# A change to a kernel

A Trainium2 kernel in raw Bass. Each change is traced through the code before it is run; then its result is given, and at the end why.

## The inputs

From the reference program:

~~~python
D_MODEL = 1024
BATCH = 1
SEQ = 1024
DEPTH = 2
MIX_WIDTH = D_MODEL
A_WIDTH = MIX_WIDTH // 2
B_WIDTH = MIX_WIDTH - A_WIDTH
A_HEADS = 4
A_V_HEAD = A_WIDTH // A_HEADS
A_QK_HEAD = A_V_HEAD // 2
B_HEAD = 64
B_Q_HEADS = B_WIDTH // B_HEAD
B_KV_HEADS = 2
B_REP = B_Q_HEADS // B_KV_HEADS
GRID_W = 64
ROPE_THETA = 10000.0
NUM_BUCKETS = 32
MAX_DISTANCE = 128
Q_BLOCK = 128
EPS = 1e-6
SPLIT_SIZES = [A_WIDTH, A_WIDTH, A_WIDTH, A_WIDTH,
               B_WIDTH, B_KV_HEADS * B_HEAD, B_KV_HEADS * B_HEAD, B_WIDTH]
IN_COLS = sum(SPLIT_SIZES)
SPLIT_POINTS = [int(v) for v in np.cumsum(SPLIT_SIZES)[:-1]]
D_MIX = D_MODEL
A_WIDTH_2 = D_MIX // 2
A_GROUPS = 8
A_GDIM = A_WIDTH_2 // A_GROUPS
CHUNK = 128
B_HEADS = 8
HEAD_DIM = (D_MIX - A_WIDTH_2) // B_HEADS
B_WIDTH_2 = B_HEADS * HEAD_DIM
IDX_HEADS = 8
IDX_DIM = HEAD_DIM
TOPK_MAX = 256
LN_EPS = 1e-5
ALPHA = (2.0 * DEPTH) ** 0.25
BETA = (8.0 * DEPTH) ** -0.25
D_IN = sum(SPLITS)
_drawn_inputs = setup_inputs
def setup_inputs(seed=0):
    out = dict(first_inputs(seed))
    for name, value in second_inputs(seed + 1).items():
        if name != "x":
            out[name + "_2"] = value
    return out
def setup_inputs(seed=0):
    import zlib
    import numpy as np
    out = dict(_drawn_inputs(seed))
    spreads = {}
    factors = {'q_norm_g': 8.0,
     'k_norm_g': 8.0,
     'v_norm_g_2': 31.692,
     'v_norm_b_2': 29.407,
     'b_spatial_2': 8.0}
    for name, (base, spread) in spreads.items():
        noise = np.random.default_rng([zlib.crc32(name.encode()), seed]).standard_normal(out[name].shape)
        drawn = base * np.exp(spread * noise) if base else spread * noise
        out[name] = __import__('jax').numpy.asarray(drawn.astype(out[name].dtype))
    for name, factor in factors.items():
        out[name] = (out[name] * factor).astype(out[name].dtype)
    return out
~~~

## The kernel

This version passes the check below. Parts that the changes do not touch are left out, as marked.

~~~python
import math
from contextlib import ExitStack
import numpy as np
import concourse.bass as bass
from concourse import mybir
ALU = mybir.AluOpType
ACT = mybir.ActivationFunctionType
F32 = mybir.dt.float32
F32R = mybir.dt.float32r
I32 = mybir.dt.int32
BF16 = mybir.dt.bfloat16
AX = mybir.AxisListType.X
P = 128
BANK = 512
D = 1024
S = 1024
T = S // P
K = D // P
HALF = S // BANK
DEPTH = 2
HD = 64
A_HEADS = 4
B_HEADS = 8
NUM_BUCKETS = 32
NREL = 2 * S - 1
EPS = 1e-6
LN_EPS = 1e-5
THETA = 10000.0
TOPK = 256
# ... lines 30 to 32 left out
def unique(name):
    _named[name] = _named.get(name, 0) + 1
    return name if _named[name] == 1 else f"{name}_{_named[name]}"
# ... lines 36 to 39 left out
        self.block = self.ctx.enter_context(self.nc.Block())
        return self
    def sem(self, name):
        s = self.nc.alloc_semaphore(unique(name))
        self.sems.append(s)
        return s
# ... lines 46 to 53 left out
                def _(sp):
                    for s in used:
                        sp.sem_clear(s)
# ... lines 57 to 60 left out
        self.eng, self.sem, self.n = eng, sem, 0
# ... lines 62 to 66 left out
    rows = S // HD
    row = np.repeat(np.arange(rows, dtype=np.float32), 64)
# ... lines 69 to 92 left out
def build(nc, a, out):
    with ExitStack() as ctx:
        def sb(name, shape, dt=F32, c=ctx):
            return c.enter_context(nc.sbuf_tensor(unique(name), shape, dt))
        ps = ctx.enter_context(nc.psum_tensor("ps", [P, 8, BANK], F32))
        ident = sb("ident", [P, P])
# ... lines 99 to 101 left out
        bias_rows = nc.dram_tensor("bias_rows", [A_HEADS, 2 * S], F32, kind="Internal")
        bias_tiles = nc.dram_tensor("bias_tiles", [A_HEADS * P, 2 * S - P], F32, kind="Internal").ap()
        env = dict(bias_tiles=bias_tiles, ps=ps, ident=ident, ones_mean=ones_mean, nhalf=nhalf, sb=sb, xcur=xcur,
                   bias_rows=bias_rows)
# ... lines 106 to 108 left out
        env.update(cond=sb("cond", [P, K]), rope2=sb("rope2", [P, T, 2, HD]))
# ... lines 110 to 115 left out
            def _(sp):
                sp.dma_start(out, xcur).then_inc(done, 16)
                sp.wait_ge(done, 16)
# ... lines 119 to 122 left out
        rows = c.enter_context(nc.sbuf_tensor("rows", [A_HEADS, 2 * S], F32))
        ps, ident = env["ps"], env["ident"]
# ... lines 125 to 140 left out
            def _(pool):
                nc.gpsimd.memset(ident[:, :], 0.0).then_inc(zeroed, 1)
                nc.gpsimd.memset(env["ones_mean"][:, :], 1.0 / P)
                nc.gpsimd.memset(env["nhalf"][:, :], -0.5)
                pool.wait_ge(zeroed, 1)
                nc.gpsimd.affine_select(out=ident[:, :], in_=ident[:, :], compare_op=ALU.not_equal, fill=1.0,
                                        base=0, pattern=[[-1, P]], channel_multiplier=1)
            @ph.block.tensor
            def _(pe):
                pe.wait_ge(loaded, 32)
                for n in range(4):
                    nc.tensor.matmul(ps[0:A_HEADS, n, :], relb[:, :], onehot[:, n * BANK:(n + 1) * BANK],
                                     start=True, stop=True).then_inc(mult, 1)
            @ph.block.vector
            def _(dve):
                for n in range(4):
                    dve.wait_ge(mult, n + 1)
                    nc.vector.tensor_copy(rows[:, n * BANK:(n + 1) * BANK], ps[0:A_HEADS, n, :]).then_inc(copied, 1)
def norm_phase(nc, env, gain_cols, bias_cols, hh, hl, centred, eps):
    ps, ident, nhalf = env["ps"], env["ident"], env["nhalf"]
    with ExitStack() as c:
        def sb(name, shape, dt=F32):
            return c.enter_context(nc.sbuf_tensor(unique(name), shape, dt))
# ... lines 164 to 167 left out
        st = sb("n_st", [P, T, 2, 6])
# ... lines 169 to 171 left out
        with Phase(nc) as ph:
# ... lines 173 to 177 left out
            Q = T // 2
            @ph.block.sync
            def _(sp):
                for t in range(T):
                    sp.dma_start(xt[:, t, :], env["xcur"][t * P:(t + 1) * P, :]).then_inc(x_in[t], 16)
            @ph.block.gpsimd
            def _(pool):
                for h in range(2):
                    pool.wait_ge(var_ready, h + 1)
                    nc.gpsimd.tensor_tensor(rstd[:, h * Q:(h + 1) * Q], var[:, h * Q:(h + 1) * Q],
                                            nhalf[:, 0:1].broadcast_to([P, Q]), ALU.pow).then_inc(rstd_ready, 1)
# ... lines 189 to 249 left out
def project_phase(nc, env, src_h, src_l, groups, split_src=None, vector_work=None):
    ps = env["ps"]
# ... lines 252 to 255 left out
        def sb(name, shape, dt=F32):
            return c.enter_context(nc.sbuf_tensor(unique(name), shape, dt))
# ... lines 258 to 263 left out
        for g, (_, n, kind, _) in enumerate(groups):
# ... lines 265 to 287 left out
            def _(sp):
                for ch in range(C):
                    g, k = divmod(ch, K)
                    if ch >= R:
                        sp.wait_ge(lo_done, ch - R + 1)
                    w, n = groups[g][0], groups[g][1]
                    sp.dma_start(raw[:, ch % R, 0:n], w(k)).then_inc(w_in[ch % R], 16)
# ... lines 295 to 415 left out
def rope_phase(nc, env, items, cos_sin, gain_rows, eps, interleaved=True):
    normed = gain_rows is not None
    split = "(n two)" if interleaved else "(two n)"
    with ExitStack() as c:
        def sb(name, shape, dt=F32):
            return c.enter_context(nc.sbuf_tensor(unique(name), shape, dt))
# ... lines 422 to 435 left out
            def _(act):
                for u, (t, j) in enumerate(units if normed else []):
                    n = items[j][1] * HD
                    if u >= 2:
                        act.wait_ge(summed, u - 1)
                    nc.scalar.activation(sq[:, u % 2, 0:n], items[j][0][:, t, 0:n], ACT.Square).then_inc(squared, 1)
            @ph.block.gpsimd
            def _(pool):
                if normed:
                    pool.wait_ge(summed, len(units) + 1)
                    nc.gpsimd.tensor_tensor(rstd[:, :, :].rearrange("p t h -> p (t h)"),
                                            ss[:, :, :].rearrange("p t h -> p (t h)"),
                                            env["nhalf"][:, 0:1].broadcast_to([P, T * nh]), ALU.pow).then_inc(powed, 1)
# ... lines 449 to 491 left out
def attend_phase(nc, env, tag, stacks, heads, values, dv, maps, bias=None, load_bias=None, causal=False,
                 finish=None):
    ps, ident = env["ps"], env["ident"]
    Z = len(stacks)
    QB = 4
    NSB = len(heads) * 2
    keys = lambda qb: (qb + 1) * P if causal else S
    tiles = lambda s: QB * (s + 1) if causal else T
# ... lines 500 to 503 left out
    with ExitStack() as c:
        def sb(name, shape, dt=F32):
            return c.enter_context(nc.sbuf_tensor(unique(tag + name), shape, dt))
        pr = sb("prob", [P, 2, maps, S])
        at = sb("attn", [P, 2, QB, S])
        stg = at[:, 0, 0:3, :].rearrange("p z (t c) -> p z t c", c=2 * HD)
        SLOTS = 4 if merged else 2
        ath = sb("attn_t_hi", [P, SLOTS, BANK], F32R)
        atl = sb("attn_t_lo", [P, SLOTS, BANK], F32R)
        nm = sb("neg_max", [P, 2, 2])
        sums = sb("sums", [P, 2, 2])
        rr = sb("recip", [P, 2, 2])
# ... lines 516 to 518 left out
        with Phase(nc) as ph:
# ... lines 520 to 535 left out
            def halves(z):
                v = stg[:, z % 3, :, :].rearrange("p t (two d) -> p t two d", two=2)
                return v
# ... lines 539 to 541 left out
            def _(sp):
                if load_bias is not None:
                    load_bias(sp).then_inc(bias_in, 16)
# ... lines 545 to 556 left out
            def query_tile(b):
                return QB * (b // QB % 2) + b % QB
# ... lines 559 to 633 left out
            def _(dve):
# ... lines 635 to 713 left out
                def finish_dve_a(n):
# ... lines 715 to 725 left out
                    else:
                        dve.wait_ge(mean_done, n + 1)
                        nc.vector.tensor_scalar(var4[:, :], ps[:, 7, 0:QB], finish["eps"], None,
                                                ALU.add).then_inc(var_done, 1)
                def finish_dve_b(n):
# ... lines 731 to 734 left out
                    ins.then_inc(diag_done, 1)
# ... lines 736 to 744 left out
            def _(pool):
                if not merged:
                    for n in range(NSB):
                        pool.wait_ge(var_done, n + 1)
                        nc.gpsimd.tensor_tensor(var4[:, :], var4[:, :], env["nhalf"][:, 0:1].broadcast_to([P, QB]),
                                                ALU.pow).then_inc(pow_done, 1)
            @ph.block.tensor
            def _(pe):
                for z, (_, _, kind) in enumerate(stacks):
# ... lines 754 to 760 left out
                    for t in range(T):
                        mm = nc.tensor.transpose(ps[:, 2 * (z % 4) + t // 4, (t % 4) * P:(t % 4 + 1) * P],
                                                 stg[:, z % 3, t, :], ident[:, :])
                    mm.then_inc(turned, 1)
                pe.wait_ge(ev_act, Z)
                pe.wait_ge(ev_dve, Z)
                pe.wait_ge(v_lo, 1)
                free = exped if bias is None else shifted
                def turn(n, j):
                    kk = first_tile[n] + j
                    pe.wait_ge(at_done, QB * (n + 1))
                    if kk >= 2:
                        pe.wait_ge(tl_done, kk - 1)
                    for i in range(tile_cols(n, j), QB):
                        mm = nc.tensor.transpose(ps[:, 4 + kk % 2, i * P:(i + 1) * P],
                                                 at[:, n % 2, i, j * P:(j + 1) * P], ident[:, :])
                    mm.then_inc(t_done, 1)
                def product(n, j):
                    kk = first_tile[n] + j
                    lo = tile_cols(n, j) * P
                    pe.wait_ge(tl_done, kk + 1)
                    if j == 0 and merged and n >= 2:
                        pe.wait_ge(tail_done, n - 1)
                    if j == 0 and not merged and n >= 1:
                        pe.wait_ge(o_read, n)
# ... lines 786 to 790 left out
                    for e, (lhs, rhs) in enumerate(terms):
                        mm = nc.tensor.matmul(ps[:, 6 + (n % 2 if merged else 0), lo:], lhs, rhs, start=(j == 0 and e == 0),
                                              stop=(j == sb_tiles[n] - 1 and e == len(terms) - 1))
                    mm.then_inc(pv_done, 1)
                def scores(b):
                    qb = query_tile(b)
                    kn = keys(qb)
                    for m in range(maps):
# ... lines 799 to 802 left out
                        for k0 in range(0, kn, BANK):
# ... lines 804 to 807 left out
                            mm = nc.tensor.matmul(o, lhs, kll[:, k0:k0 + w], start=False, stop=True)
                        mm.then_inc(sc_done, 1)
                def run(g):
                    n, i = divmod(g, QB)
                    if g == 0:
                        scores(0)
                    if i == 0 and g + 1 < NB:
                        scores(g + 1)
                    for sbk, j in tiles_of(g):
                        turn(sbk, j)
                    if i > 0 and merged and g + 1 < NB:
                        scores(g + 1)
                    for sbk, j in tiles_of(g - 1):
                        product(sbk, j)
                    if i > 0 and not merged and g + 1 < NB:
                        scores(g + 1)
                    if not merged and i == 2 and 0 <= n - 2 < NSB:
                        pe.wait_ge(o_sq_done, n - 1)
                        if n >= 3:
                            pe.wait_ge(tail_done, n - 2)
                        for q in range(QB):
                            mm = nc.tensor.matmul(ps[:, 7, q:q + 1], osq[:, q * P:(q + 1) * P],
                                                  env["ones_mean"][:, 0:1], start=True, stop=True)
                        mm.then_inc(mean_done, 1)
                    if not merged and i == 3 and 0 <= n - 2 < NSB:
                        pe.wait_ge(diag_done, n - 1)
# ... lines 834 to 839 stand in the diff
            return c.enter_context(nc.sbuf_tensor(unique(name), shape, dt))
        xt = sb("f_x", [P, T, D])
        sq = sb("f_sq", [P, 2, D])
        ss = sb("f_ss", [P, T])
        rstd = sb("f_rstd", [P, T])
        with Phase(nc) as ph:
            x_in = ph.sems_of("x_in", T)
            squared, var_done, pow_done, own, row_done, stored, gain_in = [ph.sem(n) for n in (
# ... lines 848 to 858 left out
            def _(act):
                for t in range(T):
                    if t >= 2:
                        act.wait_ge(squared, t - 1)
                    nc.scalar.activation(sq[:, t % 2, :], y[:, t, :], ACT.Square,
                                         accum_out=ss[:, t:t + 1]).then_inc(squared, 1)
            @ph.block.gpsimd
            def _(pool):
                pool.wait_ge(var_done, 1)
                nc.gpsimd.tensor_tensor(rstd[:, :], ss[:, :], env["nhalf"][:, 0:1].broadcast_to([P, T]), ALU.pow).then_inc(pow_done, 1)
            @ph.block.vector
            def _(dve):
# ... lines 871 to 873 left out
                nc.vector.tensor_scalar(ss[:, :], ss[:, :], 1.0 / D, eps, ALU.mult, ALU.add).then_inc(var_done, 1)
                dve.wait_ge(pow_done, 1)
                for t in range(T):
# ... lines 877 to 879 left out
                    nc.vector.tensor_tensor(xt[:, t, :], xt[:, t, :], y[:, t, :], ALU.add).then_inc(row_done, 1)
def first_layer(nc, a, env, l):
    with ExitStack() as outer:
        def sb(name, shape, dt=F32, c=outer):
            return c.enter_context(nc.sbuf_tensor(unique(name), shape, dt))
# ... lines 885 to 892 left out
        with Phase(nc) as ph:
            loaded, own, dot, exped = [ph.sem(n) for n in ("loaded", "own", "dot", "exped")]
            def row(name):
                return a[name][l].rearrange("(o n) -> o n", o=1)
            @ph.block.sync
            def _(sp):
# ... lines 899 to 904 left out
                sp.dma_start(consts[:, :], bcast_rows(row("layer_constants"))).then_inc(loaded, 16)
                sp.dma_start(qk_gain[:, 0, :], bcast_rows(row("q_norm_g"))).then_inc(loaded, 16)
                sp.dma_start(qk_gain[:, 1, :], bcast_rows(row("k_norm_g"))).then_inc(loaded, 16)
            @ph.block.scalar
            def _(act):
                act.wait_ge(dot, 1)
                nc.scalar.activation(small[:, 2:4], small[:, 0:2], ACT.Exp).then_inc(exped, 1)
            @ph.block.vector
            def _(dve):
# ... lines 914 to 917 left out
                nc.vector.reduce_sum(small[:, 0:2], lam_sc[:, :, :], AX).then_inc(dot, 1)
                dve.wait_ge(exped, 1)
# ... lines 920 to 922 left out
        with ExitStack() as hs:
            hh = hs.enter_context(nc.sbuf_tensor(unique("hh"), [P, K, S], F32R, side="right"))
            hl = hs.enter_context(nc.sbuf_tensor(unique("hl"), [P, K, S], F32R, side="right"))
            norm_phase(nc, env, g_cols, None, hh, hl, False, EPS)
            y = sb("y1", [P, K, S])
            inner = outer.enter_context(ExitStack())
            bq = sb("bq", [P, T, 512], c=inner)
            bkv = sb("bkv", [P, T, 256], c=inner)
# ... lines 931 to 944 left out
        with ExitStack() as hs:
            st = sb("a_stack", [P, 6, S], F32R, c=hs)
            vv = sb("a_values", [P, 2, T, P], F32R, c=hs)
            bias_t = sb("a_bias", [P, 2 * S - P], c=hs)
            with nc.Fori(0, A_HEADS) as h:
                stacks, head = [], []
                for m in range(2):
                    col = bass.ds(h * P + m * HD, HD)
                    q, k_hi, k_lo = st[:, 3 * m, :], st[:, 3 * m + 1, :], st[:, 3 * m + 2, :]
                    stacks += [(aq[:, :, col], q, "hl"), (ak[:, :, col], k_hi, "hh"), (ak[:, :, col], k_lo, "ll")]
                    head.append((q, k_hi, k_lo))
                def load_bias(sp):
                    return sp.dma_start(bias_t[:, :], env["bias_tiles"][bass.ds(h * P, P), :])
                attend_phase(nc, env, "a_", stacks, [head],
                             (av[:, :, bass.ds(h * P, P)], vv[:, 0, :, :], vv[:, 1, :, :]), P, 2,
                             bias=lambda qb: bias_t[:, (T - 1 - qb) * P:(T - 1 - qb) * P + S],
                             load_bias=load_bias,
                             finish=dict(neg_lam=neg_lam, eps=EPS, gain=g_sub[:, 1:2],
                                         y=lambda _, s: y[:, bass.ds(h, 1), s * BANK:(s + 1) * BANK].rearrange(
                                             "p o n -> p (o n)")))
        qs.close()
        cs = sb("cos_sin_t", [P, T, 2, HD], c=inner)
        with Phase(nc) as ph:
            loaded = ph.sem("loaded")
            @ph.block.sync
            def _(sp):
                for e in range(2):
# ... lines 972 to 990 stand in the diff
            yh = sb("yh", [P, K, S], F32R, c=os_)
            yl = sb("yl", [P, K, S], F32R, c=os_)
            def w(c0, n):
                return lambda k: a["w_out"][l, k * P:(k + 1) * P, c0:c0 + n]
            project_phase(nc, env, yh, yl, [
                (w(0, 512), 512, "tok", lambda t: yo[:, t, 0:512]),
                (w(512, 512), 512, "tok", lambda t: yo[:, t, 512:1024])], split_src=y)
        gain = sb("post_gain", [P, D])
        residual_phase(nc, env, yo, gain, EPS, a["post_norm_g"][l].rearrange("(o n) -> o n", o=1))
def positions_phase(nc, a, env):
# ... lines 1001 to 1006 left out
    H = HD // 2
    with ExitStack() as c:
        def sb(name, shape, dt=F32):
            return c.enter_context(nc.sbuf_tensor(unique(name), shape, dt))
        pi = sb("pos_int", [P, T], I32)
# ... lines 1012 to 1019 left out
        with Phase(nc) as ph:
            loaded, own, reduced, waved = [ph.sem(n) for n in ("loaded", "own", "reduced", "waved")]
            @ph.block.sync
            def _(sp):
                with nc.allow_non_contiguous_dma(reason="rows to columns"):
                    sp.dma_start(pi[:, :], a["positions_2"].rearrange("o (t p) -> p (o t)", p=P)).then_inc(loaded, 16)
                    sp.dma_start(cin[:, :], a["c_2"].rearrange("o (k p) -> p (o k)", p=P)).then_inc(loaded, 16)
                sp.dma_start(freq[:, :], bcast_rows(a["inv_freq"])).then_inc(loaded, 16)
            @ph.block.scalar
            def _(act):
                act.wait_ge(loaded, 48)
                nc.scalar.activation(cth[:, :], cin[:, :], ACT.Tanh, scale=0.5).then_inc(waved, 1)
                for e in range(2):
                    act.wait_ge(reduced, e + 1)
                    nc.scalar.activation(trig[:, e, :, :], red[:, e, :, :], ACT.Sin).then_inc(waved, 1)
# ... lines 1035 to 1058 left out
def modulation_phase(nc, a, env, l, shift, scale, gate):
    ps, ident = env["ps"], env["ident"]
    G = 3 * D // BANK
    with ExitStack() as c:
        def sb(name, shape, dt=F32):
            return c.enter_context(nc.sbuf_tensor(unique(name), shape, dt))
# ... lines 1065 to 1068 left out
        with Phase(nc) as ph:
            w_in = ph.sems_of("ada_in", 4)
            b_in, cond_done, summed, added, turned = [ph.sem(n) for n in
                                                      ("b_in", "cond_done", "summed", "added", "turned")]
            @ph.block.sync
            def _(sp):
                for k in range(K):
                    if k >= 4:
                        sp.wait_ge(summed, k - 3)
                    sp.dma_start(wa[:, k % 4, :], a["w_ada_2"][l, k * P:(k + 1) * P, :]).then_inc(w_in[k % 4], 16)
                sp.dma_start(ba[:, :], bcast_rows(a["b_ada_2"][l].rearrange("(o n) -> o n", o=1))).then_inc(b_in, 16)
            @ph.block.tensor
            def _(pe):
                pe.wait_ge(cond_done, 1)
                for k in range(K):
# ... lines 1084 to 1087 left out
                    mm.then_inc(summed, 1)
                pe.wait_ge(added, G)
                for q in range(4):
# ... lines 1091 to 1093 left out
                    mm.then_inc(turned, 1)
# ... lines 1095 to 1111 left out
def select_keys(nc, dve, own, masks, mask_at, work, picks, tallies):
    FIRST = TOPK // P
    NB = T - FIRST
    KEEP, PREFIX, TRIAL = 0, 1, 2
    COUNT, SIGN, NEED = 0, 1, 2
    sides = [(FIRST, FIRST + 2, FIRST + 5), (FIRST + 1, FIRST + 3, FIRST + 4)]
    order = [qb for side in sides for qb in side]
# ... lines 1119 to 1123 left out
    def scores(qb):
        return masks[:, mask_at(qb):mask_at(qb + 1)]
# ... lines 1126 to 1135 left out
    turn = [0]
# ... lines 1137 to 1188 left out
    for qb in order:
# ... lines 1190 to 1193 left out
    for qb in order:
        n = (qb + 1) * P
        equal, rank = work[:, 0, 0:n], work[:, 1, 0:n]
# ... lines 1197 to 1206 left out
def index_phase(nc, env, q_idx, k_idx, q_st, masks, mask_at):
    ps, ident = env["ps"], env["ident"]
    FIRST = TOPK // P
    LOW = -3.0e38
    Z = B_HEADS + 2
    with ExitStack() as c:
        def sb(name, shape, dt=F32):
            return c.enter_context(nc.sbuf_tensor(unique(name), shape, dt))
        room = sb("i_room", [P, 3, S])
        stg = room[:, 0:3, :].rearrange("p z (t c) -> p z t c", c=2 * HD)
# ... lines 1217 to 1226 left out
            def halves(z):
                return stg[:, z % 3, :, :].rearrange("p t (two d) -> p t two d", two=2)
            def source(z):
                return k_idx[:, :, 0:HD] if z < 2 else q_idx[:, :, (z - 2) * HD:(z - 1) * HD]
            def twice(z):
                return source(z).unsqueeze(2).broadcast_to([P, T, 2, HD])
# ... lines 1233 to 1324 left out
def spatial_phase(nc, a, env, l, v, u_t, y):
    ps, ident = env["ps"], env["ident"]
    W = 512
    G = 8
    with ExitStack() as c:
        def sb(name, shape, dt=F32):
            return c.enter_context(nc.sbuf_tensor(unique(name), shape, dt))
# ... lines 1332 to 1335 left out
        st = sb("s_st", [P, T, 6])
# ... lines 1337 to 1339 left out
        with Phase(nc) as ph:
# ... lines 1341 to 1345 left out
            def _(sp):
                sp.dma_start(ws[:, :, :], a["w_spatial_2"][l].rearrange("g t s -> t g s")).then_inc(loaded, 16)
                sp.dma_start(bs[:, :, :].rearrange("p g t -> p (g t)"),
                             bcast_rows(a["b_spatial_2"][l].rearrange("(o g) t -> o (g t)", o=1))).then_inc(loaded, 16)
                for e, name in enumerate(("v_norm_g_2", "v_norm_b_2")):
                    sp.dma_start(gb[:, e, :], bcast_rows(a[name][l].rearrange("(o n) -> o n", o=1))).then_inc(loaded, 16)
            @ph.block.scalar
            def _(act):
                for b in range(2):
                    act.wait_ge(turned, b + 1)
                    nc.scalar.activation(wt[:, 4 * b:4 * b + 4, :].rearrange("p g t -> p (g t)"), ps[:, b, :],
                                         ACT.Copy).then_inc(copied, 1)
# ... lines 1358 to 1366 left out
            def _(dve):
# ... lines 1368 to 1379 left out
                for n, (p, h) in enumerate(units):
                    dve.wait_ge(mixed, n + 1)
                    for e in range(2):
                        rows = slice(e * HD, (e + 1) * HD)
                        bias = bs[rows, 2 * p + e, :].unsqueeze(1).broadcast_to([HD, 4, P])
                        nc.vector.tensor_tensor(
                            tmp[rows, n % 2, :].rearrange("p (c t) -> p c t", t=P),
                            ps[rows, 2 + 2 * (n % 3) + e, :].rearrange("p (c t) -> p c t", t=P), bias,
                            ALU.add).then_inc(taken, 1)
# ... lines 1389 to 1394 left out
            def _(pe):
                pe.wait_ge(loaded, 64)
                for b in range(2):
                    for j in range(4):
                        mm = nc.tensor.transpose(ps[:, b, j * P:(j + 1) * P], ws[:, 4 * b + j, :], ident[:, :])
                    mm.then_inc(turned, 1)
                pe.wait_ge(masked, 1)
                pe.wait_ge(normed, T)
                for n, (p, h) in enumerate(units):
# ... lines 1404 to 1410 left out
                    mm.then_inc(mixed, 1)
def close_phase(nc, a, env, l, y, gate):
    with ExitStack() as c:
        def sb(name, shape, dt=F32):
            return c.enter_context(nc.sbuf_tensor(unique(name), shape, dt))
        xt = sb("c_x", [P, T, D])
        gb = sb("c_gain", [P, 2, D])
        st = sb("c_st", [P, T, 2, 6])
        mv = sb("c_mv", [P, T, 2])
        var = sb("c_var", [P, T])
        with Phase(nc) as ph:
            x_in = ph.sems_of("x_in", T)
            gain_in, own, var_done, pow_done, row_done, stored = [ph.sem(n) for n in (
# ... lines 1424 to 1435 left out
            def _(pool):
                pool.wait_ge(var_done, 1)
                nc.gpsimd.tensor_tensor(var[:, :], var[:, :], env["nhalf"][:, 0:1].broadcast_to([P, T]),
                                        ALU.pow).then_inc(pow_done, 1)
            @ph.block.vector
            def _(dve):
# ... lines 1442 to 1449 left out
                nc.vector.tensor_scalar(var[:, :], mv[:, :, 1], LN_EPS, None, ALU.add).then_inc(var_done, 1)
                dve.wait_ge(gain_in, 32)
                dve.wait_ge(pow_done, 1)
                for t in range(T):
# ... lines 1454 to 1456 left out
                    nc.vector.tensor_tensor(y[:, t, :], y[:, t, :], gb[:, 1, :], ALU.add).then_inc(row_done, 1)
def second_layer(nc, a, env, l):
    with ExitStack() as outer:
        def sb(name, shape, dt=F32, c=outer):
            return c.enter_context(nc.sbuf_tensor(unique(name), shape, dt))
        gate = sb("gate2", [P, D])
        shift = sb("shift", [P, K])
        scale = sb("scale", [P, K])
        modulation_phase(nc, a, env, l, shift, scale, gate)
        def mask_at(qb):
            return P * qb * (qb + 1) // 2
        with ExitStack() as hs:
            hh = hs.enter_context(nc.sbuf_tensor(unique("hh"), [P, K, S], F32R, side="right"))
            hl = hs.enter_context(nc.sbuf_tensor(unique("hl"), [P, K, S], F32R, side="right"))
            norm_phase(nc, env, scale, shift, hh, hl, True, LN_EPS)
            y_at = nc.sbuf_base
            y = sb("y2", [P, K, S])
            q_st = nc.alloc_sbuf_tensor_at(unique("i_queries"), [P, B_HEADS, S], F32R, offset=-(-y_at // 32) * 32)
            inner = outer.enter_context(ExitStack())
            q = sb("q2", [P, T, 512], c=inner)
            kv = sb("kv2", [P, T, 2 * HD], c=inner)
            masks = sb("masks", [P, mask_at(T)], c=inner)
            def w(c0, n):
                return lambda k: a["w_in_2"][l, k * P:(k + 1) * P, c0:c0 + n]
            with ExitStack() as xs:
                q_idx = sb("q_idx", [P, T, 512], c=xs)
                k_idx = sb("k_idx", [P, T, HD + B_HEADS], c=xs)
                project_phase(nc, env, hh, hl, [
                    (w(2688, 512), 512, "tok", lambda t: q_idx[:, t, :]),
# ... lines 1486 to 1496 stand in the diff
                (w(512, 512), 512, "tok", lambda t: v[:, t, :]),
                (w(0, 512), 512, "feat", lambda f, h: u_t[:, f, h * BANK:(h + 1) * BANK]),
                (w(1536, 512), 512, "tok", lambda t: q[:, t, :]),
                (w(2048, 128), 128, "tok", lambda t: kv[:, t, :])],
# ... lines 1501 to 1519 stand in the diff
            yh = sb("yh", [P, K, S], F32R, c=os_)
            yl = sb("yl", [P, K, S], F32R, c=os_)
            def w(c0, n):
                return lambda k: a["w_out_2"][l, k * P:(k + 1) * P, c0:c0 + n]
            project_phase(nc, env, yh, yl, [
                (w(0, 512), 512, "tok", lambda t: yo[:, t, 0:512]),
                (w(512, 512), 512, "tok", lambda t: yo[:, t, 512:1024])], split_src=y)
# ... lines 1527 to 1551 left out
~~~

## The check

Each version is built for the chip and then run in the instruction-level simulator with its race detector on. The run must end, and the outputs must be finite and agree with the reference within bounds. A version can fail by a data race, a semaphore race, a deadlock, NaN or inf, wrong values, a read of memory that it has not written, or a refusal by the build. The simulator fills memory that was never written with NaN and refuses most reads of bytes that still belong to an earlier tile.

## Change 1, to the kernel above

~~~diff
--- before.py
+++ after.py
@@ -834,6 +834,314 @@
                         nc.tensor.matmul(ps[:, 7, :], env["ones_mean"][:, :], osq[:, :], start=True,
                                          stop=True).then_inc(spread, 1)
                 blocks(run)
+def heads_phase(nc, env, tag, groups, heads, y_of, bias=None):
+    causal = bias is not None
+    ps, ident = env["ps"], env["ident"]
+    QB, RING, SLOTS, NS = 4, 10, 4, 4
+    H = len(heads)
+    NB, NSB = T * H, 2 * H
+    group = [gi for _, gi in heads]
+    first_of = {gi: group.index(gi) for gi in range(len(groups))}
+    def query_tile(g):
+        return g % T
+    def keys(g):
+        return (query_tile(g) + 1) * P if causal else S
+    def tiles(n):
+        return QB * (n % 2 + 1) if causal else T
+    def tile_lo(n, j):
+        return max(0, j - QB * (n % 2)) * P if causal else 0
+    stacks = []
+    for h, (_, gi) in enumerate(heads):
+        lead = -4 if h == 0 else T * (h - 1) + 1
+        if first_of[gi] == h:
+            stacks.append((("k", gi, "hh"), lead))
+            stacks.append((("k", gi, "ll"), lead + 1))
+            lead += 2
+        stacks.append((("q", h, "hl"), lead))
+    Z = len(stacks)
+    START = -5
+    END = NB + 11
+    plan = {g: [] for g in range(START, END + 1)}
+    for z, (_, at) in enumerate(stacks):
+        plan[at].append(("stack", z, 0))
+        plan[at if at < 0 else at + 1].append(("stack", z, 1))
+    for n in range(NSB):
+        per = tiles(n) // QB
+        for j in range(tiles(n)):
+            plan[QB * n + 5 + j // per].append(("attn", n, j))
+    order = [e for g in range(START, END + 1) for e in plan[g]]
+    number = {e: i for i, e in enumerate(order)}
+    attn = [e for e in order if e[0] == "attn"]
+    rank = {e: i for i, e in enumerate(attn)}
+    moved = {}
+    for side in range(2):
+        for i, e in enumerate([e for e in order if e[0] == "stack" and e[2] == side]):
+            moved[e] = i + 1
+    hi_rank, lo_rank = {}, {}
+    for z, ((_, _, kind), _) in enumerate(stacks):
+        if kind in ("hh", "hl"):
+            hi_rank[z] = len(hi_rank) + 1
+        if kind in ("ll", "hl"):
+            lo_rank[z] = len(lo_rank) + 1
+    staged_at = {}
+    for z, (_, at) in enumerate(stacks):
+        staged_at.setdefault(at - 1, []).append(z)
+    last_tile = [number["attn", n, tiles(n) - 1] + 1 for n in range(NSB)]
+    last_rank = [rank["attn", n, tiles(n) - 1] + 1 for n in range(NSB)]
+    with ExitStack() as c:
+        def sb(name, shape, dt=F32):
+            return c.enter_context(nc.sbuf_tensor(unique(tag + name), shape, dt))
+        stk = sb("stack", [P, Z, S], F32R)
+        vv = sb("values", [P, len(groups), T, P], F32R)
+        pr = sb("prob", [P, RING, S])
+        stg = sb("stage", [P, 3, T, 2 * HD])
+        ath = sb("attn_t_hi", [P, SLOTS, BANK], F32R)
+        atl = sb("attn_t_lo", [P, SLOTS, BANK], F32R)
+        nm = sb("neg_max", [P, NS])
+        sums = sb("sums", [P, NS])
+        rr = sb("recip", [P, NS])
+        o_hi = sb("o_hi", [P, BANK])
+        o_lo = sb("o_lo", [P, BANK])
+        where = {}
+        for z, ((what, i, kind), _) in enumerate(stacks):
+            where[what, i, kind] = stk[:, z, :]
+        with Phase(nc) as ph:
+            (stg_hi, stg_lo, turned, stk_act, stk_dve, v_hi, v_lo, scored, shifted, exped, recip, normed, th_done,
+             tl_done, pv_done, o_read, o_sum, y_done) = [ph.sem(tag + n) for n in (
+                 "stg_hi", "stg_lo", "turned", "stk_act", "stk_dve", "v_hi", "v_lo", "scored", "shifted", "exped",
+                 "recip", "normed", "th_done", "tl_done", "pv_done", "o_read", "o_sum", "y_done")]
+            def source(z):
+                what, i, _ = stacks[z][0]
+                return groups[i][0] if what == "k" else heads[i][0]
+            def halves(z):
+                return stg[:, z % 3, :, :].rearrange("p t (two d) -> p t two d", two=2)
+            def twice(z):
+                return source(z).unsqueeze(2).broadcast_to([P, T, 2, HD])
+            def bank(e):
+                return 4 + number[e] % 3
+            def score_view(g):
+                pair = 2 * (g % 2)
+                kn = keys(g)
+                if kn > BANK:
+                    return ps[:, pair:pair + 2, 0:kn // 2]
+                return ps[:, pair, 0:kn]
+            def row_view(row, g):
+                kn = keys(g)
+                return row.rearrange("p (b n) -> p b n", b=2) if kn > BANK else row
+            def prob(g):
+                return pr[:, g % RING, 0:keys(g)]
+            def prob_free(eng, g):
+                if g >= RING:
+                    eng.wait_ge(turned, last_tile[(g - RING) // QB])
+            @ph.block.scalar
+            def _(act):
+                def stage(z):
+                    kind = stacks[z][0][2]
+                    if kind == "ll":
+                        return
+                    if z >= 3:
+                        act.wait_ge(turned, number["stack", z - 3, 1] + 1)
+                    if kind == "hh":
+                        ins = nc.scalar.activation(halves(z).bitcast(F32R), twice(z), ACT.Copy)
+                    else:
+                        ins = nc.scalar.activation(halves(z)[:, :, 0, :].bitcast(F32R), source(z), ACT.Copy,
+                                                   scale=HD ** -0.5)
+                    ins.then_inc(stg_hi, 1)
+                def take(e):
+                    if e[0] == "stack":
+                        if e[2] == 0:
+                            act.wait_ge(turned, number[e] + 1)
+                            nc.scalar.activation(stk[:, e[1], 0:BANK], ps[:, bank(e), :], ACT.Copy).then_inc(stk_act, 1)
+                        return
+                    kk, lo = rank[e], tile_lo(e[1], e[2])
+                    act.wait_ge(turned, number[e] + 1)
+                    if kk >= SLOTS:
+                        act.wait_ge(pv_done, kk - SLOTS + 1)
+                    nc.scalar.activation(ath[:, kk % SLOTS, lo:], ps[:, bank(e), lo:], ACT.Copy).then_inc(th_done, 1)
+                def close(n):
+                    rows = slice((n // 2 % 2) * HD, (n // 2 % 2 + 1) * HD)
+                    act.wait_ge(pv_done, last_rank[n])
+                    if n >= 1:
+                        act.wait_ge(o_sum, n)
+                    nc.scalar.activation(o_hi[rows, :], ps[0:HD, 7, :], ACT.Copy).then_inc(o_read, 1)
+                    if n >= 1:
+                        act.wait_ge(y_done, n)
+                    nc.scalar.activation(o_lo[rows, :], ps[HD:2 * HD, 7, :], ACT.Copy).then_inc(o_read, 1)
+                def exponent(g):
+                    act.wait_ge(shifted, g + 1)
+                    if g >= NS:
+                        act.wait_ge(recip, g - NS + 1)
+                    if causal:
+                        src, sign = prob(g), -1.0
+                    else:
+                        prob_free(act, g)
+                        src, sign = row_view_flat(g), 1.0
+                    nc.scalar.activation(prob(g), src, ACT.Exp, bias=nm[:, g % NS:g % NS + 1], scale=sign,
+                                         accum_out=sums[:, g % NS:g % NS + 1]).then_inc(exped, 1)
+                def row_view_flat(g):
+                    pair = 2 * (g % 2)
+                    return ps[:, pair:pair + 2, :].rearrange("p b n -> p (b n)")
+                for g in range(START, END + 1):
+                    for e in plan.get(g - 1, []):
+                        take(e)
+                    n = (g - 10) // QB
+                    if (g - 10) % QB == 0 and 0 <= n < NSB:
+                        close(n)
+                    if 0 <= g < NB:
+                        exponent(g)
+                    for z in staged_at.get(g, []):
+                        stage(z)
+                    if 1 <= g <= len(groups):
+                        nc.scalar.activation(vv[:, g - 1, :, 0:HD], groups[g - 1][1], ACT.Copy).then_inc(v_hi, 1)
+            @ph.block.vector
+            def _(dve):
+                def stage(z):
+                    kind = stacks[z][0][2]
+                    if kind == "hl":
+                        dve.wait_ge(stg_hi, hi_rank[z])
+                        nc.vector.scalar_tensor_tensor(halves(z)[:, :, 1, :], source(z), HD ** -0.5,
+                                                       halves(z)[:, :, 0, :], ALU.mult,
+                                                       ALU.subtract).then_inc(stg_lo, 1)
+                    elif kind == "ll":
+                        if z >= 3:
+                            dve.wait_ge(turned, number["stack", z - 3, 1] + 1)
+                        dve.wait_ge(stg_hi, hi_rank[z - 1])
+                        nc.vector.tensor_tensor(halves(z), twice(z), halves(z - 1), ALU.subtract).then_inc(stg_lo, 1)
+                def take(e):
+                    if e[0] == "stack":
+                        if e[2] == 1:
+                            dve.wait_ge(turned, number[e] + 1)
+                            nc.vector.tensor_copy(stk[:, e[1], BANK:], ps[:, bank(e), :]).then_inc(stk_dve, 1)
+                        return
+                    kk, lo = rank[e], tile_lo(e[1], e[2])
+                    dve.wait_ge(th_done, kk + 1)
+                    if kk >= SLOTS:
+                        dve.wait_ge(pv_done, kk - SLOTS + 1)
+                    nc.vector.tensor_tensor(atl[:, kk % SLOTS, lo:], ps[:, bank(e), lo:],
+                                            ath[:, kk % SLOTS, lo:].bitcast(F32), ALU.subtract).then_inc(tl_done, 1)
+                def shift(g):
+                    dve.wait_ge(scored, g + 1)
+                    if g >= NS:
+                        dve.wait_ge(exped, g - NS + 1)
+                    out = nm[:, g % NS:g % NS + 1]
+                    if causal:
+                        prob_free(dve, g)
+                        nc.vector.tensor_tensor_reduce(out=row_view(prob(g), g), in0=score_view(g),
+                                                       in1=row_view(bias(query_tile(g)), g), scale=-1.0,
+                                                       scalar=3.0e38, op0=ALU.add, op1=ALU.min,
+                                                       accum_out=out).then_inc(shifted, 1)
+                    else:
+                        pair = 2 * (g % 2)
+                        nc.vector.tensor_reduce(out, ps[:, pair:pair + 2, :].rearrange("p b n -> p (b n)"), AX,
+                                                ALU.max, negate=True).then_inc(shifted, 1)
+                def invert(g):
+                    dve.wait_ge(exped, g + 1)
+                    if g >= NS:
+                        dve.wait_ge(normed, g - NS + 1)
+                    nc.vector.reciprocal(rr[:, g % NS:g % NS + 1], sums[:, g % NS:g % NS + 1]).then_inc(recip, 1)
+                for g in range(START, END + 1):
+                    if 0 <= g < NB:
+                        shift(g)
+                    if 1 <= g <= NB:
+                        invert(g - 1)
+                    for e in plan.get(g - 1, []):
+                        take(e)
+                    for z in staged_at.get(g, []):
+                        stage(z)
+                    if 1 <= g <= len(groups):
+                        dve.wait_ge(v_hi, g)
+                        nc.vector.tensor_tensor(vv[:, g - 1, :, HD:], groups[g - 1][1],
+                                                vv[:, g - 1, :, 0:HD].bitcast(F32), ALU.subtract).then_inc(v_lo, 1)
+            @ph.block.gpsimd
+            def _(pool):
+                def close(n):
+                    h = n // 2
+                    rows = slice((h % 2) * HD, (h % 2 + 1) * HD)
+                    pool.wait_ge(o_read, 2 * n + 2)
+                    pool.wait_ge(normed, min(QB * n + 10, NB))
+                    nc.gpsimd.tensor_tensor(o_lo[rows, :], o_lo[rows, :], o_hi[rows, :], ALU.add).then_inc(o_sum, 1)
+                    pool.wait_ge(o_sum, n + 1)
+                    y = y_of(h, n % 2)
+                    nc.gpsimd.tensor_tensor(y, y, o_lo[rows, :], ALU.mult).then_inc(y_done, 1)
+                    pool.wait_ge(y_done, n + 1)
+                for g in range(START, END + 1):
+                    if 1 <= g <= NB:
+                        b = g - 1
+                        pool.wait_ge(recip, b + 1)
+                        nc.gpsimd.tensor_scalar(prob(b), prob(b), rr[:, b % NS:b % NS + 1], 0.5, ALU.mult,
+                                                ALU.mult).then_inc(normed, 1)
+                    n = (g - 10) // QB
+                    if (g - 10) % QB == 0 and 0 <= n < NSB:
+                        close(n)
+            @ph.block.tensor
+            def _(pe):
+                def bank_free(e):
+                    i = number[e]
+                    if i < 3:
+                        return
+                    before = order[i - 3]
+                    if before[0] == "stack":
+                        pe.wait_ge(stk_dve if before[2] else stk_act, moved[before])
+                    else:
+                        pe.wait_ge(tl_done, rank[before] + 1)
+                def turn(e):
+                    bank_free(e)
+                    if e[0] == "stack":
+                        z, side = e[1], e[2]
+                        if side == 0:
+                            if stacks[z][0][2] == "hh":
+                                pe.wait_ge(stg_hi, hi_rank[z])
+                            else:
+                                pe.wait_ge(stg_lo, lo_rank[z])
+                        for i in range(QB):
+                            mm = nc.tensor.transpose(ps[:, bank(e), i * P:(i + 1) * P], stg[:, z % 3, QB * side + i, :],
+                                                     ident[:, :])
+                    else:
+                        _, n, j = e
+                        if j == 0:
+                            pe.wait_ge(normed, QB * (n + 1))
+                        for i in range(tile_lo(n, j) // P, QB):
+                            mm = nc.tensor.transpose(ps[:, bank(e), i * P:(i + 1) * P],
+                                                     pr[:, (QB * n + i) % RING, j * P:(j + 1) * P], ident[:, :])
+                    mm.then_inc(turned, 1)
+                def product(e):
+                    if e[0] == "stack":
+                        return
+                    _, n, j = e
+                    kk, lo = rank[e], tile_lo(n, j)
+                    pe.wait_ge(tl_done, kk + 1)
+                    v = vv[:, group[n // 2], j, :]
+                    if kk == 0 or (j == 0 and group[n // 2] != group[(n - 1) // 2]):
+                        pe.wait_ge(v_lo, group[n // 2] + 1)
+                    if j == 0 and n >= 1:
+                        pe.wait_ge(o_read, 2 * n)
+                    nc.tensor.matmul(ps[:, 7, lo:], v, ath[:, kk % SLOTS, lo:], start=(j == 0), stop=False)
+                    nc.tensor.matmul(ps[:, 7, lo:], v, atl[:, kk % SLOTS, lo:], start=False,
+                                     stop=(j == tiles(n) - 1)).then_inc(pv_done, 1)
+                def scores(g):
+                    h, qb = divmod(g, T)
+                    if qb == 0:
+                        z = max(i for i, (s, _) in enumerate(stacks) if s == ("q", h, "hl"))
+                        pe.wait_ge(stk_act, moved["stack", z, 0])
+                        pe.wait_ge(stk_dve, moved["stack", z, 1])
+                    if g >= 2:
+                        pe.wait_ge(shifted if causal else exped, g - 1)
+                    q = where["q", h, "hl"][:, qb * P:(qb + 1) * P]
+                    kn = keys(g)
+                    w = BANK if not causal else kn // 2 if kn > BANK else max(kn, 2 * P)
+                    for b in range(2 if kn > BANK else 1):
+                        o = ps[:, 2 * (g % 2) + b, 0:w]
+                        cols = slice(b * w, (b + 1) * w)
+                        nc.tensor.matmul(o, q, where["k", group[h], "hh"][:, cols], start=True, stop=False)
+                        mm = nc.tensor.matmul(o, q, where["k", group[h], "ll"][:, cols], start=False, stop=True)
+                    mm.then_inc(scored, 1)
+                for g in range(START, END + 1):
+                    for e in plan[g]:
+                        turn(e)
+                    if 0 <= g + 1 < NB:
+                        scores(g + 1)
+                    for e in plan.get(g - 2, []):
+                        product(e)
 def residual_phase(nc, env, y, gain_row, eps, gain_dram):
     with ExitStack() as c:
         def sb(name, shape, dt=F32):
@@ -972,19 +1280,10 @@
                     sp.dma_start(cs[:, :, e, :], a["cos_sin"][e].rearrange("(t p) d -> p t d", p=P)).then_inc(loaded, 16)
                 sp.wait_ge(loaded, 32)
         rope_phase(nc, env, [(bq, 8, 0), (bkv, 2, 1)], cs, qk_gain, EPS)
-        with ExitStack() as hs:
-            st = sb("b_stack", [P, 6, S], F32R, c=hs)
-            vv = sb("b_values", [P, T, P], F32R, c=hs)
-            with nc.Fori(0, 2) as g:
-                kcol = bass.ds(g * HD, HD)
-                stacks = [(bkv[:, :, kcol], st[:, 0, :], "hh"), (bkv[:, :, kcol], st[:, 1, :], "ll")]
-                heads = []
-                for r in range(4):
-                    stacks.append((bq[:, :, bass.ds(g * 4 * HD + r * HD, HD)], st[:, 2 + r, :], "hl"))
-                    heads.append([(st[:, 2 + r, :], st[:, 0, :], st[:, 1, :])])
-                attend_phase(nc, env, "b_", stacks, heads, (bkv[:, :, bass.ds(P + g * HD, HD)], vv, None), HD, 1,
-                             finish=dict(y=lambda r, s: y[(r % 2) * HD:(r % 2 + 1) * HD, bass.ds(4 + 2 * g + r // 2, 1),
-                                                          s * BANK:(s + 1) * BANK].rearrange("p o n -> p (o n)")))
+        heads_phase(nc, env, "b_", [(bkv[:, :, i * HD:(i + 1) * HD], bkv[:, :, P + i * HD:P + (i + 1) * HD])
+                                    for i in range(2)],
+                    [(bq[:, :, h * HD:(h + 1) * HD], h // 4) for h in range(B_HEADS)],
+                    lambda h, half: y[(h % 2) * HD:(h % 2 + 1) * HD, 4 + h // 2, half * BANK:(half + 1) * BANK])
         inner.close()
         yo = sb("yo", [P, T, D])
         with ExitStack() as os_:
@@ -1486,11 +1785,12 @@
                     (w(3200, 72), 72, "tok", lambda t: k_idx[:, t, :])])
                 rope_phase(nc, env, [(q_idx, 8, 0), (k_idx, 1, 0)], env["rope2"], None, 0.0, interleaved=False)
                 index_phase(nc, env, q_idx, k_idx, q_st, masks, mask_at)
-            u_t = sb("u_t", [P, 4, S], c=inner)
-            v = sb("v2", [P, T, 512], c=inner)
-            work = sb("select_rows", [P, 2, S], c=inner)
-            picks = sb("select_bits", [P, 3, T - TOPK // P], I32, c=inner)
-            tallies = sb("select_counts", [P, 3, T - TOPK // P], c=inner)
+            late = outer.enter_context(ExitStack())
+            u_t = sb("u_t", [P, 4, S], c=late)
+            v = sb("v2", [P, T, 512], c=late)
+            work = sb("select_rows", [P, 2, S], c=late)
+            picks = sb("select_bits", [P, 3, T - TOPK // P], I32, c=late)
+            tallies = sb("select_counts", [P, 3, T - TOPK // P], c=late)
             project_phase(nc, env, hh, hl, [
                 (w(2176, 512), 512, "gate", lambda f, h: y[:, 4 + f, h * BANK:(h + 1) * BANK]),
                 (w(1024, 512), 512, "gate", lambda f, h: y[:, f, h * BANK:(h + 1) * BANK]),
@@ -1501,19 +1801,11 @@
                 vector_work=lambda dve, own: select_keys(nc, dve, own, masks, mask_at, work, picks, tallies))
         rope_phase(nc, env, [(q, 8, 0), (kv, 1, 0)], env["rope2"], None, 0.0, interleaved=False)
         spatial_phase(nc, a, env, l, v, u_t, y)
-        with ExitStack() as hs:
-            st = sb("x_stack", [P, 6, S], F32R, c=hs)
-            vv = sb("x_values", [P, T, P], F32R, c=hs)
-            with nc.Fori(0, 2) as g:
-                stacks = [(kv[:, :, 0:HD], st[:, 0, :], "hh"), (kv[:, :, 0:HD], st[:, 1, :], "ll")]
-                heads = []
-                for r in range(4):
-                    stacks.append((q[:, :, bass.ds(g * 4 * HD + r * HD, HD)], st[:, 2 + r, :], "hl"))
-                    heads.append([(st[:, 2 + r, :], st[:, 0, :], st[:, 1, :])])
-                attend_phase(nc, env, "x_", stacks, heads, (kv[:, :, HD:2 * HD], vv, None), HD, 1,
-                             bias=lambda qb: masks[:, mask_at(qb):mask_at(qb + 1)], causal=True,
-                             finish=dict(y=lambda r, s: y[(r % 2) * HD:(r % 2 + 1) * HD, bass.ds(4 + 2 * g + r // 2, 1),
-                                                          s * BANK:(s + 1) * BANK].rearrange("p o n -> p (o n)")))
+        late.close()
+        heads_phase(nc, env, "x_", [(kv[:, :, 0:HD], kv[:, :, HD:2 * HD])],
+                    [(q[:, :, h * HD:(h + 1) * HD], 0) for h in range(B_HEADS)],
+                    lambda h, half: y[(h % 2) * HD:(h % 2 + 1) * HD, 4 + h // 2, half * BANK:(half + 1) * BANK],
+                    bias=lambda qb: masks[:, mask_at(qb):mask_at(qb + 1)])
         inner.close()
         yo = sb("yo2", [P, T, D])
         with ExitStack() as os_:
~~~

### Trace

1. The hunks in order.
   - `heads_phase` is added. It allocates stack, value, ring, stage and turned-tile buffers. Scores use PSUM banks 0-3, transposes use 4-6 and products use 7. It has 18 semaphores and a Python-built `plan`.
   - In the first layer, the two-trip loop over `attend_phase` "b_" is replaced by one call with 2 groups and 8 heads.
   - In the second layer, `u_t`, `v`, `work`, `picks` and `tallies` move from `inner` to `late`.
   - In the second layer, the "x_" loop is replaced by `late.close()` and a causal call with 1 group.

2. Space, first layer. Z is 8 q plus 4 k, so 12. Per partition: stack 48 KiB, values 8, ring 40, stage 12, `ath` and `atl` 16, `o_hi` and `o_lo` 4, giving 128 KiB. Live beside it: y1 32, bq 16, bkv 8, cs 4, the small ones about 2, and `ident` with `ones_mean` about 1. The sum is near 191 KiB against about 208 usable (the Trainium skill, SBUF page). The causal call has Z = 10 and one value group, so 116 KiB beside y2 32, q2 16, kv2 4, masks 18, gate 4 and the small ones, about 195 KiB. Both fit with over 5 KiB to spare.

3. `late` is entered after `inner` and closed before it. `spatial_phase`, which reads `v` and `u_t`, precedes `late.close()`. Allocation order stays nested.

4. Score operands. In the causal case, keys(4) = 640 gives w = 320 in two banks, and `score_view` reads `0:kn // 2`, also 320. keys(0) = 128 gives w = 256, of which 128 are read; both lie in the written stack. Shapes agree.

5. Small-slot reuse. `nm` slot: shift(4) waits `exped` ≥ 1, which is exp(0). `sums`: exponent(4) waits `recip` ≥ 1. `rr`: invert(4) waits `normed` ≥ 1. Ring: row 10 waits `turned` ≥ `last_tile[0]`, after which no transpose of rows 0-3 remains. Is the in-place scaling by Pool finished before that? Yes: `turn` for j = 0 waits `normed` ≥ QB*(n+1). These close.

6. Stage slots. Can ScalarE overwrite stack 0's slot for z = 3 while VectorE still reads `halves(0)` for z = 1? z = 3 is staged at iteration 0, after exponent(0), which waits for shift(0). VectorE issues shift(0) after the z = 1 subtraction, and z = 1's `stg_lo` gates PE's transpose before any score. Ordered.

7. Bank 7. Product (n, 0) waits `o_read` ≥ 2n, hence both ScalarE evacuations. `o_hi` waits `o_sum` and `o_lo` waits `y_done`. Pool waits `o_read` ≥ 2n+2. For the noncausal call, close(0) on ScalarE stands in iteration 10 and needs products of plan[8], issued by PE in iteration 10; PE's turns there need takes of plan[9], which ScalarE issues before close(0). Closed.

8. Banks 4-6 are a ring of three over `order`. `bank_free(e)` waits for the element three before to be taken. How many elements may one plan entry hold?
   - PE, iteration g: turns all of `plan[g]`, then `scores(g + 1)`.
   - VectorE, iteration g+1: `shift(g+1)` waits `scored` ≥ g+2, then `invert(g)`, and only then takes `plan[g]`.
   - So all of `plan[g]` must be turned before VectorE takes any of it. A fourth element in one entry would need the first of the same entry taken.

9. Early trips, first layer. The k hh stack is at -4, ll at -3, q at -2, with both sides in the same negative entry, so 2 each. There is no shift before g = 0. h = 1 has lead 1: plan[1] and plan[2] hold one stack side each. From g = 5 on, tiles(n) = 8 and per = 2, so every entry has 2 attn elements. h = 2 has lead 9: plan[9] and plan[10] hold 1 + 2 = 3. A middle entry of 3 passes, because its third element needs only one from an earlier entry.

10. Second group. `group` is [0,0,0,0,1,1,1,1], so `first_of[1]` = 4. For h = 4, lead = 8*3+1 = 25. k hh is at 25, k ll at 26, q at 27. With `plan[at if at < 0 else at + 1]` for side 1:
    - plan[25]: hh side 0, plus attn (5,0), (5,1): 3.
    - plan[26]: hh side 1, ll side 0, plus attn (5,2), (5,3): 4.
    - plan[27]: ll side 1, q side 0, plus attn (5,4), (5,5): 4.

    The attn entries follow from 4*5+5 + j//2, so j = 2, 3 give 26.

11. Following plan[26] on PE. The stacks were appended first, so the fourth element is attn (5,3), and `order[i - 3]` is ("stack", 6, 1), with k1 hh being z = 6. `before[2]` is 1, so PE waits `stk_dve` ≥ `moved[before]`. That increment is VectorE's `tensor_copy(stk[:, e[1], BANK:], ...)` from take, in VectorE iteration 27 through `plan.get(g - 1)`. Before it, in the same stream, stands `shift(27)`: `dve.wait_ge(scored, 28)`. The 28th `scored` comes from scores(27), which PE issues in iteration 26 after the turns of plan[26]. PE is waiting in those turns.

12. Can anything break the cycle? Only VectorE increments `stk_dve`, exactly once per side-1 stack, and `moved` counts in that order, so no other increment meets the count. `scored` comes only from PE's `scores`. Waits stand in each engine's own stream, so neither can be passed. ScalarE's take and Pool increment neither semaphore. The cycle holds on every schedule.

13. Does the causal call share it? It has one group, so k stacks exist only at -4 and -3. Attn entries hold at most 2 (per = 1 or 2) plus one stack side, so 3 at most. It does not.

14. Weighing. Steps 5-7 show waits for every reuse before iteration 26 and step 2 finds room. The PE and VectorE cycle at plan[26] of the first layer's call is certain and met first: `stk_dve` for stack 6 side 1 against `scored` ≥ 28. The forecast is a deadlock.

Verdict before the run: it deadlocks (chance of passing: 3 in 100).

### Result

The version deadlocked.

~~~text
DeadlockException: Deadlock detected!
simulate(): machine quiescent with 38 timeline(s) still parked — deadlock:
  core 0 I-4163: parked on SemWait { wait: SyncWait { sync_type: semaphore, id: 186, ant_name: Some("b_pv_done"), wait_mode: sem_ge_imm, wait_value: Some(40), wait_reg: None }, receive_overhead_ns: 4 }
  core 0 I-4955: parked on SemWait { wait: SyncWait { sync_type: semaphore, id: 172, ant_name: Some("b_stg_hi"), wait_mode: sem_ge_imm, wait_value: Some(7), wait_reg: None }, receive_overhead_ns: 7 }
  core 0 I-5536: parked on SemWait { wait: SyncWait { sync_type: semaphore, id: 187, ant_name: Some("b_o_read"), wait_mode: sem_ge_imm, wait_value: Some(10), wait_reg: None }, receive_overhead_ns: 8 }
  core 0 I-6247: parked on SemWait { wait: SyncWait { sync_type: semaphore, id: 176, ant_name: Some("b_stk_dve"), wait_mode: sem_ge_imm, wait_value: Some(7), wait_reg: None }, receive_overhead_ns: 29 }
[cut]
~~~

## Trying a fix

Step 11 found it: the parked "b_stk_dve" ≥ 7 is PE's wait on side 1 of stack 6 inside plan[26]. "b_pv_done" ≥ 40 and "b_stg_hi" ≥ 7 show that ScalarE's close(4) and VectorE's stage(8) already park in iteration 26, before shift(27). Entries must hold three.

~~~diff
--- before.py
+++ after.py
@@ -856,6 +856,7 @@
         if first_of[gi] == h:
             stacks.append((("k", gi, "hh"), lead))
-            stacks.append((("k", gi, "ll"), lead + 1))
-            lead += 2
+            gap = 1 if h == 0 else 2
+            stacks.append((("k", gi, "ll"), lead + gap))
+            lead += 2 * gap
         stacks.append((("q", h, "hl"), lead))
     Z = len(stacks)
~~~

Stacks 6, 7 and 8 move to 25, 27 and 29, so plan[25] to plan[30] hold one stack side and two attn elements each, and every third-before element lies in an earlier entry. The last side is taken in iteration 31, just in time for scores(32), which PE issues after plan[31]; shift(31) needs only scores(31). Space is unchanged. The risk left is a fault in the second group's products or in the causal call, which the first run never reached. Chance of passing: 85 in 100.

The patched version passed the check.

The run confirms that at most three elements per `plan` entry cures the deadlock and that no second fault shows in the simulator; the patched version was not run on a chip. "Entries must hold three" is too strong: other entries hold two or fewer, and three is the upper limit where something the freeing engines await, such as `scores(g + 1)`, stands after the turns of the entry. Stack 6 does not move: it stands at 25 before and after the patch, and only stacks 7 and 8 move. The patch gives up two iterations of slack before `scores(32)`. The causal call has one group and needs no mending.

## Why change 1 failed

Each engine's stream reaches its waits in program order, so an increment that stands behind a wait cannot help to satisfy it; the code shows this. PE turns a whole `plan` entry before the products that `close` awaits, and the takes of that entry come an iteration later. With four elements for three banks, the last turn of `plan[26]` needs one of those takes, which VectorE reaches only after its `stage(8)`; that waits for ScalarE's `stage(8)`, which stands behind `close(4)`. `attend_phase` was protected: it turned all stacks first, then waited `ev_act` and `ev_dve` for Z. The same semaphores would hang a chip too; that is not run on one.

The trace in hindsight. Steps 10 to 12 decided it, with the four elements of `plan[26]` and `stk_dve` ≥ `moved[before]`. The cycle described there is real, but it is not where VectorE stopped: step 11 put its block at `shift(27)`, and the message has it one iteration earlier, in `stage(8)` behind ScalarE's `close(4)`.

Step 7 holds for `close(0)`, but its "Closed" is false when read for the whole noncausal call. At `close(4)` the turns of `plan[26]` also need a take of `plan[26]`, from iteration 27. Step 14 is false where it says that the cycle against `scored` ≥ 28 is "met first": the ring through ScalarE closes before VectorE reaches `shift(27)`. Its "waits for every reuse before iteration 26" rests on steps 5 to 7, which sampled only a few trips. Step 9's "every entry has 2 attn elements" holds only up to `plan[68]`; the later entries have none, which does not bear on the deadlock.

The patched version settles the ordering doubts for the simulator only.

To carry over. When transposes rotate through a ring of banks under a per-iteration plan, count the elements in every plan entry, including where a second group's stacks land among attention tiles. If an entry exceeds the ring, check that nothing the freeing engines await, directly or through another engine, stands after those transposes on the same queue.
